# FFN down-projection: the change-over from the first to the second round of block products rewritten as one explicitly ordered section, with the weight-cutting helper and the row finish adjusted to match

A Trainium2 kernel in Tile, reviewed for correctness before it was run.

## The reference

~~~python
import math
import jax, jax.numpy as jnp
from jax import lax
import numpy as np
D_MODEL = 1024
BATCH = 1
SEQ = 512
DEPTH = 1
ATTN_HEAD_DIM = 64
ATTN_Q_HEADS = 16
ATTN_KV_HEADS = 2
ATTN_GROUP = ATTN_Q_HEADS // ATTN_KV_HEADS
ATTN_WIDTH = ATTN_Q_HEADS * ATTN_HEAD_DIM
ATTN_KV_WIDTH = ATTN_KV_HEADS * ATTN_HEAD_DIM
WINDOW = 128
ATTN_BLOCK = 128
HGRN_EXPAND = 128
HGRN_HEADS = D_MODEL // HGRN_EXPAND
HGRN_K = HGRN_EXPAND
HGRN_V = D_MODEL // HGRN_HEADS
HGRN_KEY_WIDTH = HGRN_HEADS * HGRN_K
HGRN_WIDTH = HGRN_HEADS * HGRN_V
CHUNK = 64
FFN_HIDDEN = -(-(8 * D_MODEL) // (3 * 256)) * 256
EPS = 1e-6
NEG_INF = -1e30
IN_SPLITS = (ATTN_WIDTH, ATTN_KV_WIDTH, ATTN_KV_WIDTH,
             HGRN_KEY_WIDTH, HGRN_KEY_WIDTH, HGRN_WIDTH, HGRN_WIDTH,
             D_MODEL, D_MODEL)
IN_WIDTH = sum(IN_SPLITS)
kernel_name = "hybrid_swa_sink_hgrn2_gated_block"
def rmsnorm(x, g):
    xf = x.astype(jnp.float32)
    y = xf * lax.rsqrt(jnp.mean(xf * xf, axis=-1, keepdims=True) + EPS)
    return (y * g.astype(jnp.float32)).astype(x.dtype)
def split_columns(p):
    idx = np.cumsum(np.array(IN_SPLITS))[:-1].tolist()
    return jnp.split(p, idx, axis=-1)
def sliding_window_sink_attention(q, k, v, sinks):
    B, S = q.shape[0], q.shape[1]
    nb = S // ATTN_BLOCK
    qb = q.reshape(B, nb, ATTN_BLOCK, ATTN_KV_HEADS, ATTN_GROUP, ATTN_HEAD_DIM)
    kb = k.reshape(B, nb, ATTN_BLOCK, ATTN_KV_HEADS, ATTN_HEAD_DIM)
    vb = v.reshape(B, nb, ATTN_BLOCK, ATTN_KV_HEADS, ATTN_HEAD_DIM)
    def with_prev(t):
        prev = jnp.concatenate([jnp.zeros_like(t[:, :1]), t[:, :-1]], axis=1)
        return jnp.concatenate([prev, t], axis=2)
    kw, vw = with_prev(kb), with_prev(vb)
    scale = 1.0 / math.sqrt(ATTN_HEAD_DIM)
    scores = jnp.einsum('bnqhgd,bnkhd->bnhgqk', qb, kw).astype(jnp.float32) * scale
    qi = jnp.arange(ATTN_BLOCK)[:, None]
    kj = jnp.arange(2 * ATTN_BLOCK)[None, :]
    rel = qi + ATTN_BLOCK - kj
    key_pos = jnp.arange(nb)[:, None, None] * ATTN_BLOCK - ATTN_BLOCK + kj[None]
    valid = (rel >= 0)[None] & (rel < WINDOW)[None] & (key_pos >= 0)
    scores = jnp.where(valid[None, :, None, None], scores, NEG_INF)
    sink = jnp.broadcast_to(
        sinks.astype(jnp.float32).reshape(1, 1, ATTN_KV_HEADS, ATTN_GROUP, 1, 1),
        scores.shape[:-1] + (1,))
    probs = jax.nn.softmax(jnp.concatenate([scores, sink], axis=-1), axis=-1)[..., :-1]
    out = jnp.einsum('bnhgqk,bnkhd->bnqhgd', probs.astype(v.dtype), vw)
    return out.reshape(B, S, ATTN_WIDTH)
def hgrn2_chunkwise(q, k, v, log_f):
    B, S, H, K = q.shape
    V = v.shape[-1]
    n = S // CHUNK
    def to_chunks(t):
        return t.reshape(B, n, CHUNK, H, t.shape[-1]).transpose(1, 0, 3, 2, 4)
    causal = jnp.tril(jnp.ones((CHUNK, CHUNK), dtype=bool))
    def step(state, inp):
        qc, kc, vc, gc = inp
        b = jnp.cumsum(gc, axis=2)
        b_mid = b[:, :, CHUNK // 2 - 1:CHUNK // 2]
        b_last = b[:, :, -1:]
        a = jnp.einsum('bhck,bhsk->bhcs', qc * jnp.exp(b - b_mid), kc * jnp.exp(b_mid - b))
        a = jnp.where(causal, a, 0.0)
        o = (jnp.einsum('bhcs,bhsv->bhcv', a, vc)
             + jnp.einsum('bhck,bhkv->bhcv', qc * jnp.exp(b), state))
        state = (jnp.exp(b_last)[:, :, 0, :, None] * state
                 + jnp.einsum('bhsk,bhsv->bhkv', kc * jnp.exp(b_last - b), vc))
        return state, o
    s0 = jnp.zeros((B, H, K, V), jnp.float32)
    _, o = lax.scan(step, s0, (to_chunks(q), to_chunks(k), to_chunks(v), to_chunks(log_f)))
    return o.transpose(1, 0, 3, 2, 4).reshape(B, S, H, V)
def hgrn2_branch(hq, hf, hi, hg, lb, norm_g):
    B, S = hq.shape[0], hq.shape[1]
    fp = hf.astype(jnp.float32)
    log_f = jnp.log(lb + (1.0 - lb) * jax.nn.sigmoid(fp))
    k = (1.0 - lb) * jax.nn.sigmoid(-fp)
    q = jax.nn.silu(hq.astype(jnp.float32))
    shp_k = (B, S, HGRN_HEADS, HGRN_K)
    o = hgrn2_chunkwise(q.reshape(shp_k), k.reshape(shp_k),
                        hi.astype(jnp.float32).reshape(B, S, HGRN_HEADS, HGRN_V),
                        log_f.reshape(shp_k))
    o = o * lax.rsqrt(jnp.mean(o * o, axis=-1, keepdims=True) + EPS)
    o = o.reshape(B, S, HGRN_WIDTH) * norm_g.astype(jnp.float32)
    o = o * jax.nn.sigmoid(hg.astype(jnp.float32))
    return o.astype(hq.dtype)
def setup_inputs(seed: int = 0) -> dict:
    key = jax.random.key(seed)
    ks = jax.random.split(key, 20)
    D, F = D_MODEL, FFN_HIDDEN
    nrm = lambda k, shape, fan_in: jax.random.normal(k, shape, jnp.float32) * fan_in ** -0.5
    gain = lambda k, shape: 1.0 + 0.05 * jax.random.normal(k, shape, jnp.float32)
    return {
        "x": jax.random.normal(ks[0], (BATCH, SEQ, D), jnp.float32),
        "norm_mix_g": gain(ks[1], (DEPTH, D)),
        "w_in": nrm(ks[2], (DEPTH, D, IN_WIDTH), D),
        "b_in": 0.01 * jax.random.normal(ks[3], (DEPTH, IN_WIDTH), jnp.float32),
        "attn_sinks": 0.5 * jax.random.normal(ks[4], (DEPTH, ATTN_Q_HEADS), jnp.float32),
        "hgrn_lb_logits": gain(ks[5], (DEPTH + 1, HGRN_KEY_WIDTH)),
        "hgrn_norm_g": gain(ks[6], (DEPTH, HGRN_WIDTH)),
        "w_branch_attn": nrm(ks[7], (DEPTH, ATTN_WIDTH, D), ATTN_WIDTH),
        "w_branch_hgrn": nrm(ks[8], (DEPTH, HGRN_WIDTH, D), HGRN_WIDTH),
        "w_out": nrm(ks[9], (DEPTH, D, D), D),
        "norm_ffn_g": gain(ks[10], (DEPTH, D)),
        "w_ffn_gate": nrm(ks[11], (DEPTH, D, F), D),
        "w_ffn_up": nrm(ks[12], (DEPTH, D, F), D),
        "w_ffn_down": nrm(ks[13], (DEPTH, F, D), F),
        "norm_final_g": gain(ks[14], (D,)),
    }
def reference(x, norm_mix_g, w_in, b_in, attn_sinks, hgrn_lb_logits, hgrn_norm_g,
              w_branch_attn, w_branch_hgrn, w_out, norm_ffn_g, w_ffn_gate, w_ffn_up,
              w_ffn_down, norm_final_g):
    lb_all = jnp.cumsum(jax.nn.softmax(hgrn_lb_logits.astype(jnp.float32), axis=0), axis=0)
    h = x
    for layer in range(DEPTH):
        u = rmsnorm(h, norm_mix_g[layer])
        p = jnp.einsum('bsd,de->bse', u, w_in[layer]) + b_in[layer]
        aq, ak, av, hq, hf, hi, hg, gate_a, gate_b = split_columns(p)
        y_attn = sliding_window_sink_attention(aq, ak, av, attn_sinks[layer])
        y_hgrn = hgrn2_branch(hq, hf, hi, hg, lb_all[layer], hgrn_norm_g[layer])
        ya = jnp.einsum('bse,ed->bsd', y_attn, w_branch_attn[layer])
        yb = jnp.einsum('bse,ed->bsd', y_hgrn, w_branch_hgrn[layer])
        merged = jax.nn.sigmoid(gate_a) * ya + jax.nn.sigmoid(gate_b) * yb
        h = h + jnp.einsum('bsd,de->bse', merged, w_out[layer])
        u = rmsnorm(h, norm_ffn_g[layer])
        z = (jax.nn.silu(jnp.einsum('bsd,df->bsf', u, w_ffn_gate[layer]))
             * jnp.einsum('bsd,df->bsf', u, w_ffn_up[layer]))
        h = h + jnp.einsum('bsf,fd->bsd', z, w_ffn_down[layer])
    return rmsnorm(h, norm_final_g)
_drawn_inputs = setup_inputs
def setup_inputs(seed=0):
    import zlib
    import numpy as np
    out = dict(_drawn_inputs(seed))
    spreads = {}
    factors = {'b_in': 5.456, 'attn_sinks': 8.0, 'hgrn_lb_logits': 8.0, 'hgrn_norm_g': 3.5}
    for name, (base, spread) in spreads.items():
        noise = np.random.default_rng([zlib.crc32(name.encode()), seed]).standard_normal(out[name].shape)
        drawn = base * np.exp(spread * noise) if base else spread * noise
        out[name] = __import__('jax').numpy.asarray(drawn.astype(out[name].dtype))
    for name, factor in factors.items():
        out[name] = (out[name] * factor).astype(out[name].dtype)
    return out
~~~

## The kernel before

This version passed the check below.

Parts that the change does not touch are left out, as marked.

~~~python
from contextlib import ExitStack, nullcontext
import concourse.bass as bass
import concourse.tile as tile
from concourse import mybir
from concourse._compat import with_exitstack
from concourse.masks import make_identity
F32 = mybir.dt.float32
F32R = mybir.dt.float32r
U32 = mybir.dt.uint32
AF = mybir.ActivationFunctionType
ALU = mybir.AluOpType
AX = mybir.AxisListType
P = 128
S = 512
NT = S // P
D = 1024
KD = D // P
HID = 2816
NF = HID // P
EPS = 1e-6
NEG = -1e30
C_K, C_V, C_HQ, C_HF, C_HI, C_HG, C_GA, C_GB = (
    1024, 1152, 1280, 2304, 3328, 4352, 5376, 6400)
NP = NF // 2
TAIL_P = 3
WARM = 28
AHEAD = 2
CST_PAD, TOP_PAD = 192, 480
class Weights:
    def __init__(self, tc, pool, units):
        self.tc, self.nc, self.pool = tc, tc.nc, pool
        self.units = units
        self.raw = {}
        self.grans = []
        for u, (kind, *_rest) in enumerate(units):
            self.grans += [(u, kind, 0), (u, kind, 1)]
        self.ready = {}
        self.done = 0
        self.pos = 0
        self.more, self.more_units = None, ()
        self.behind = []
    def load(self, u):
        if u >= len(self.units) or u in self.raw:
            return
        kind, w, c0 = self.units[u]
        if u in self.more_units and self.more is None:
            return
        pool = self.more if u in self.more_units else self.pool
        t = pool.tile([P, 2048], F32, tag="raw", bufs=2, name=f"raw{u}")
        if kind == "r1":
            self.nc.sync.dma_start(
                t.rearrange("p (f n) -> p f n", f=2),
                w[c0 * P:(c0 + 2) * P, :].rearrange("(f p) n -> p f n", p=P))
        elif kind == "r2":
            for i, r in enumerate(c0):
                self.nc.sync.dma_start(t[:, D * i:D * i + D], w[r * P:r * P + P, :])
        elif kind == "n":
            k0, n0 = c0
            self.nc.sync.dma_start(
                t.rearrange("p (k n) -> p k n", k=4),
                w[k0 * P:(k0 + 4) * P, n0:n0 + 512].rearrange("(k p) n -> p k n", p=P))
        else:
            self.nc.sync.dma_start(
                t.rearrange("p (k n) -> p k n", k=KD),
                w[:, c0:c0 + 256].rearrange("(k p) n -> p k n", p=P))
        self.raw[u] = t
    def load_half(self, u, half):
        kind, w, c0 = self.units[u]
        if u not in self.raw:
            self.raw[u] = self.pool.tile([P, 2048], F32, tag="raw", bufs=2, name=f"raw{u}")
        self.nc.sync.dma_start(
            self.raw[u].rearrange("p (k n) -> p k n", k=KD)[:, :, half * P:half * P + P],
            w[:, c0 + half * P:c0 + half * P + P].rearrange("(k p) n -> p k n", p=P))
    def split(self, i, pool=None, bufs=3, high=None, low=None, low_after=None):
        u, kind, half = self.grans[i]
        self.load(u)
        for v in range(u + 1, u + (4 if self.more else 2 if u else 1)):
            self.load(v)
        nc, raw = self.nc, self.raw[u]
        if kind == "c":
            src = raw.rearrange("p (k n) -> p k n", k=KD)[:, :, half * P:(half + 1) * P]
            shape = dict(k=KD)
        else:
            n = 256 if kind == "k" else 512
            src = raw[:, half * 1024:(half + 1) * 1024].rearrange("p (k n) -> p k n", n=n)
            shape = dict(n=n)
        size = 1024
        with ExitStack() as order:
            for ins in self.behind:
                order.enter_context(self.tc.issue_after(ins))
            self.cut(i, kind, u, half, raw, src, shape, pool or self.pool, bufs, high, low,
                     low_after)
    def cut(self, i, kind, u, half, raw, src, shape, pool, bufs, high, low, low_after):
        nc, size = self.nc, 1024
        if kind in ("r1", "r2"):
            self.sums(u, half, raw)
            if kind == "r1" and not half:
                src, size = src[:, 1:2, :], 512
        h = pool.tile([P, 1024], F32R, tag="wh", bufs=bufs, name=f"wh{i}")
        l = pool.tile([P, 1024], F32R, tag="wl", bufs=bufs, name=f"wl{i}")
        hv = h[:, 0:size].rearrange("p (k n) -> p k n", **shape)
        lv = l[:, 0:size].rearrange("p (k n) -> p k n", **shape)
        if high is None:
            nc.scalar.activation(hv, src, AF.Copy)
        else:
            high.tensor_copy(hv, src)
        with low_after or nullcontext():
            (low or nc.vector).tensor_tensor(lv, src, hv.bitcast(F32), ALU.subtract)
        self.ready[i] = (hv, lv)
        self.done = i + 1
    def sums(self, u, half, raw):
        kind, _, rows = self.units[u]
        x = [raw[:, 512 * i:512 * i + 512] for i in range(4)]
        add = lambda o, i0, i1: self.nc.vector.tensor_tensor(o, i0, i1, ALU.add)
        if kind == "r2":
            if rows[half] % 2 == 0:
                add(x[2 * half + 1], x[2 * half], x[2 * half + 1])
        elif not half:
            add(x[1], x[1], x[3])
        else:
            add(x[3], x[0], x[1])
            add(x[2], x[2], x[3])
    def get(self, limit=None):
        i = self.pos
        self.pos += 1
        last = min(i + AHEAD, len(self.grans) - 1 if limit is None else limit)
        while self.done <= last:
            self.split(self.done)
        return self.ready.pop(i)
@with_exitstack
def block_kernel(ctx: ExitStack, tc: tile.TileContext, x, norm_mix_g, w_in, b_in,
# ... lines 132 to 134 left out
    dve, pool_e, pe = nc.vector, nc.gpsimd, nc.tensor
    tables = dict(last=None)
    def raw_ins(ins):
        return getattr(ins, "ins", ins)
    def act(out_, in_, func, **kw):
        if func not in (AF.Sigmoid, AF.Exp, AF.Ln):
            return nc.scalar.activation(out_, in_, func, **kw)
        if tables["last"] is None:
            ins = nc.scalar.activation(out_, in_, func, **kw)
        else:
            with tc.issue_after(tables["last"]):
                ins = nc.scalar.activation(out_, in_, func, **kw)
        tables["last"] = raw_ins(ins)
        return ins
    tt, stt = dve.tensor_tensor, dve.scalar_tensor_tensor
    x2, out2 = x[0], out[0]
    w_in, w_ba, w_bh, w_out = w_in[0], w_branch_attn[0], w_branch_hgrn[0], w_out[0]
    w_g, w_u, w_d = w_ffn_gate[0], w_ffn_up[0], w_ffn_down[0]
    def newpool(name, side, space=None):
        kw = dict(space=space) if space is not None else {}
        kw["reuse_waits"] = "tile"
        return tc.alloc_tile_pool(name=name, bufs=1, side=side, **kw)
    units = [("c", w_in, C_K), ("c", w_in, 0)]
    for p in range(1, 4):
        units += [("c", w_in, 256 * p), ("c", w_in, C_GA + 256 * (p - 1))]
    units += [("c", w_in, C_GA + 768)]
    for p in range(4):
        units += [("k", w_in, C_HI + 256 * p), ("c", w_in, C_HF + 256 * p),
                  ("c", w_in, C_HQ + 256 * p), ("c", w_in, C_HG + 256 * p)]
    for p in range(4):
        units += [("c", w_ba, 256 * p)]
    units += [("c", w_in, C_GB), ("c", w_in, C_GB + 256)]
    for p in range(4):
        units += [("c", w_bh, 256 * p)]
        if p < 2:
            units += [("c", w_in, C_GB + 512 + 256 * p)]
    units += [("n", w_out, (k0, n0)) for n0 in (0, 512) for k0 in (0, 4)]
    ffn = []
    for p in range(NP):
        ffn += [("g", p)] + ([("d", p - 1)] if p else []) + [("u", p)]
    ffn += [("d", NP - 1)]
    for kind, p in ffn:
        units += [("r1", w_d, 2 * p) if kind == "d" else
                  ("c", w_g if kind == "g" else w_u, 256 * p)]
    rows2 = list(range(NF - 2 * TAIL_P))
    rows2 += list(range(NF - 2 * TAIL_P, NF, 2)) + list(range(NF - 2 * TAIL_P + 1, NF, 2))
    units += [("r2", w_d, tuple(rows2[i:i + 2])) for i in range(0, NF, 2)]
    cst = newpool("cst", "left")
    cst.tile([P, CST_PAD // 4], F32, name="pad")
    top = newpool("top", "right")
    top.tile([P, TOP_PAD // 4], F32, name="toppad")
    wpool = newpool("w", "left")
    upool = newpool("u", "left")
    W = Weights(tc, wpool, units)
    W.more_units = [len(units) - NP + q for q in range(NP) if q % 4 > 1]
    ident = cst.tile([P, P], F32, name="ident")
    make_identity(nc, ident)
    ones = cst.tile([P, P], F32, name="ones")
    dve.memset(ones, 1.0)
    neghalf = cst.tile([P, 16], F32, name="neghalf")
    dve.memset(neghalf, -0.5)
    low = cst.tile([P, P], F32, name="low")
    pool_e.affine_select(low, ones, pattern=[[-1, P]], compare_op=ALU.is_ge, fill=0.0,
                         base=0, channel_multiplier=1)
    up = cst.tile([P, P], F32, name="up")
    pool_e.affine_select(up, ones, pattern=[[1, P]], compare_op=ALU.is_ge, fill=0.0,
                         base=0, channel_multiplier=-1)
    low_m = low.bitcast(U32).unsqueeze(1).broadcast_to([P, NT, P])
    up_m = up.bitcast(U32).unsqueeze(1).broadcast_to([P, NT, P])
    uh = upool.tile([P, KD, S], F32R, name="uh")
    ul = upool.tile([P, KD, S], F32R, name="ul")
    hib = upool.tile([P, D], F32, name="hib")
    reset = upool.tile([P, S], F32, name="reset")
    dve.memset(reset, 1.0)
    dve.memset(reset.rearrange("p (a b) -> p a b", b=64)[:, :, 0:1], 0.0)
    spool = newpool("start", "right")
    psum = newpool("ps", "left", bass.MemoryType.PSUM)
    def ps1(shape, name):
        return psum.tile(shape, F32, tag="s1", bufs=3, name=name)
    def ps2(shape, name):
        return psum.tile(shape, F32, tag="s2", bufs=1, name=name)
    def psb(shape, name):
        return psum.tile(shape, F32, tag="big", bufs=3, name=name)
    xt = spool.tile([P, NT, D], F32, name="xt")
    rows = spool.tile([90, P], F32, name="rows")
    grow = spool.tile([8, P], F32, name="grow")
# ... lines 221 to 237 left out
    sinks = cst.tile([P, 16], F32, name="sinks")
# ... lines 239 to 243 left out
    prm = cst.tile([P, 90], F32, name="prm")
    g_mix = cst.tile([P, 8], F32, name="g_mix")
    def rms_scale(dst, ssq, n, tmp):
        dve.tensor_scalar(tmp, ssq, 1.0 / n, EPS, ALU.mult, ALU.add)
        pool_e.tensor_tensor(dst, tmp, neghalf[:, 0:tmp.shape[-1]], ALU.pow)
    ssq = spool.tile([P, NT], F32, name="ssq")
    rstd = spool.tile([P, NT], F32, name="rstd")
    def normalize(t):
        junk = spool.tile([P, D], F32, tag="junk", bufs=2, name="junk")
        act(junk, xt[:, t, :], AF.Square, accum_out=ssq[:, t:t + 1])
        rms_scale(rstd[:, t:t + 1], ssq[:, t:t + 1], D, ssq[:, t:t + 1])
        return raw_ins(dve.tensor_scalar(xt[:, t, :], xt[:, t, :], rstd[:, t:t + 1], None,
                                         ALU.mult))
    def transposed(half):
        xs = [ps1([P, 2, 256], "xs") for _ in range(3)] + [ps2([P, 4, 256], "xs")]
        views = [xs[j % 4][:, j // 4, :] for j in range(KD)]
        for t2 in range(2):
            t = 2 * half + t2
            if half == 0:
                normalize(t)
            for j in range(KD):
                pe.transpose(views[j][:, t2 * P:t2 * P + P], xt[:, t, j * P:(j + 1) * P],
                             ident)
        return views, xs[3][:, 2, 0:90]
    def split_u(half, views):
        hs = slice(half * 256, half * 256 + 256)
        for j in range(KD):
            ins = act(uh[:, j, hs], views[j], AF.Copy, scale=g_mix[:, j:j + 1])
            ins2 = stt(ul[:, j, hs], views[j], g_mix[:, j:j + 1], uh.bitcast(F32)[:, j, hs],
                ALU.mult, ALU.subtract)
        return raw_ins(ins), raw_ins(ins2)
    def project_half(ps, w, half):
        (wh, wl), hs = w, slice(half * 256, half * 256 + 256)
        for k in range(KD):
            pe.matmul(ps[:, hs], wh[:, k, :], uh[:, k, hs], start=k == 0, stop=False)
            pe.matmul(ps[:, hs], wh[:, k, :], ul[:, k, hs], start=False, stop=False)
        for k in range(KD):
            pe.matmul(ps[:, hs], wl[:, k, :], uh[:, k, hs], start=False, stop=k == KD - 1)
    pe.transpose(pg[:, 0:8], grow, ident[0:8, 0:8])
    copied = raw_ins(act(g_mix, pg[:, 0:8], AF.Copy))
    views, _ = transposed(0)
    W.split(0)
    with tc.issue_after(copied):
        W.split(1, low=pool_e)
    after_h, after_l = split_u(0, views)
    with tc.issue_after(after_h):
        for t in (2, 3):
            scaled_x = normalize(t)
    views, pp = transposed(1)
    psk, psv0 = psb([P, S], "ps_k"), psb([P, S], "ps_v")
    w0, w1 = W.get(limit=1), W.get(limit=1)
    project_half(psk, w0, 0)
    project_half(psv0, w1, 0)
    split_u(1, views)
    pe.transpose(pp, rows, ident[0:90, 0:90])
    dve.tensor_copy(prm, pp)
    with tc.issue_after(after_l):
        W.split(2, high=dve, low_after=tc.issue_after(scaled_x))
    w2 = W.get(limit=2)
    psq0 = ps1([P, S], "ps_q0")
    project_half(psq0, w2, 0)
    project_half(psk, w0, 1)
    project_half(psv0, w1, 1)
    project_half(psq0, w2, 1)
    g_ffn, g_hn, lg0, lg1 = prm[:, 58:66], prm[:, 66:74], prm[:, 74:82], prm[:, 82:90]
    sink8 = cst.tile([P, 16], F32, name="sink8")
    dve.tensor_scalar(sink8, sinks, 8.0, None, ALU.mult)
    spool.release()
    gpool = newpool("gates", "left")
    ypool = newpool("y", "right")
    h0 = newpool("h0", "right")
    h1 = newpool("h1", "right")
    ap = newpool("attn", "right")
    m1 = gpool.tile([P, KD, S], F32, name="m1")
    yh = ypool.tile([P, KD, S], F32R, tag="h", name="yh")
    yl = ypool.tile([P, KD, S], F32R, tag="l", name="yl")
    lb = cst.tile([P, 8], F32, name="lb")
    omlb = cst.tile([P, 8], F32, name="omlb")
    nhfb = cst.tile([P, 8], F32, name="nhfb")
    def lower_bounds():
        lmx = h1.tile([P, 8], F32, name="lmx")
        le = h1.tile([P, 16], F32, name="le")
        lsum = h1.tile([P, 8], F32, name="lsum")
        tt(lmx, lg0, lg1, ALU.max)
        tt(le[:, 0:8], lg0, lmx, ALU.subtract)
        tt(le[:, 8:16], lg1, lmx, ALU.subtract)
        act(le, le, AF.Exp)
        tt(lsum, le[:, 0:8], le[:, 8:16], ALU.add)
        dve.reciprocal(lsum, lsum)
        tt(lb, le[:, 0:8], lsum, ALU.mult)
        dve.tensor_scalar(omlb, lb, -1.0, 1.0, ALU.mult, ALU.add)
        dve.tensor_scalar(nhfb, prm[:, C_HF // P:C_HF // P + 8], -1.0, None, ALU.mult)
    def bias(col):
        return prm[:, col // P:col // P + 1]
    def mm3k(ps, wh, wl, ah, al, k):
        pe.matmul(ps, wh[:, k, :], ah[:, k, :], start=k == 0, stop=False)
        pe.matmul(ps, wh[:, k, :], al[:, k, :], start=False, stop=False)
        return raw_ins(pe.matmul(ps, wl[:, k, :], ah[:, k, :], start=False,
                                 stop=k == KD - 1))
    def mm3(ps, wh, wl, ah, al):
        for k in range(KD):
            mm3k(ps, wh, wl, ah, al, k)
            if k in (2, 5):
                yield
    def mm3n(ps, ah, al, t, wh, wl, k0, first, last, nk=4):
        ts = slice(t * P, (t + 1) * P)
        for k in range(nk):
# ... lines 351 to 360 left out
    khh = [ap.tile([P, S], F32R, name=f"khh{g}") for g in range(2)]
    kll = [ap.tile([P, S], F32R, name=f"kll{g}") for g in range(2)]
    vhl = [ap.tile([P, NT, P], F32R, name=f"vhl{g}") for g in range(2)]
# ... lines 364 to 372 left out
    vT = ap.tile([P, 2, S], F32, tag="yq", bufs=1, name="vT")[:, 0, :]
# ... lines 374 to 384 left out
    def evac_q(c):
        def go(ps):
            bq = bias(c)
            for par in range(2):
                q = ap.tile([P, S], F32R, tag="q", bufs=8, name="qst")
# ... lines 390 to 400 left out
    def scores(i, n):
# ... lines 402 to 412 left out
        st = ap.tile([P, 4, 129], F32, tag="S", bufs=2, name="st")
# ... lines 414 to 419 left out
        mx = ap.tile([P, 4], F32, tag="mx", bufs=2, name="mx")
        dve.tensor_reduce(mx, st, AX.X, ALU.max)
        dve.tensor_scalar(mx, mx, -0.125, None, ALU.mult)
        sm = ap.tile([P, 4], F32, tag="sm", bufs=2, name="sm")
# ... lines 424 to 430 left out
    def probs(i, n):
# ... lines 432 to 435 left out
        ph = ap.tile([P, 4, P], F32R, tag="ph", bufs=2, name="ph")
        pl = ap.tile([P, 4, P], F32R, tag="pl", bufs=2, name="pl")
# ... lines 438 to 441 left out
        else:
            cur, prev = [], []
            for nm, src in (("h", ph), ("l", pl)):
                c = ap.tile([P, 4, P], F32R, tag="c" + nm, bufs=1, name="c" + nm)
# ... lines 446 to 448 left out
                v = ap.tile([P, 4, P], F32R, tag="v" + nm, bufs=1, name="v" + nm)
# ... lines 450 to 456 left out
    def outputs(i, n):
        g = i // 2
        ns = slice(n * P, (n + 1) * P)
        if n == 0:
            yqs[i] = ap.tile([P, 2, S], F32, tag="yq", bufs=1, name="yq")
# ... lines 462 to 466 left out
        lo = ap.tile([64, 4, P], F32, tag="lo", bufs=1, name="lo")
# ... lines 468 to 476 left out
    def open_hgrn():
# ... lines 478 to 480 left out
        pools["of"] = pools["o"].tile([P, KD, S], F32, name="of")
        pools["aT"] = [pools["h"].tile([P, NT, P], F32, name=f"aT{i}") for i in range(2)]
# ... lines 483 to 490 left out
    def T(tag, shape=(P, S), bufs=1, pool=None):
        return (pool or pools["h"]).tile(list(shape), F32, tag=tag, bufs=bufs, name=tag)
# ... lines 493 to 530 left out
    def hgrn_prep(hd):
# ... lines 532 to 545 left out
        EB = b
# ... lines 547 to 556 left out
        KS, QS = e, EB
# ... lines 558 to 565 left out
    def hgrn_intra(hd):
# ... lines 567 to 576 left out
        A = pools["aT"][hd % 2]
# ... lines 578 to 601 left out
    def hgrn_outputs(hd):
        z = hd_state[hd]
        A = pools["aT"][hd % 2]
# ... lines 605 to 667 left out
    for _ in stream():
        for f, args in beside.pop(slot, ()):
            f(*args)
        slot += 1
# ... lines 672 to 674 left out
    pools["h"].release()
    h1.release()
    h0.release()
    mp = newpool("m", "right")
    ohlp = newpool("ohl", "right")
    oh = ohlp.tile([P, KD, S], F32R, name="oh")
    ol = ohlp.tile([P, KD, S], F32R, name="ol")
    for j in range(KD):
        act(oh[:, j, :], pools["of"][:, j, :], AF.Copy)
        tt(ol[:, j, :], pools["of"][:, j, :], oh.bitcast(F32)[:, j, :], ALU.subtract)
    def run(gen):
        for _ in gen:
            pass
    mh = ypool.tile([P, KD, S], F32R, tag="h", name="mh")
    ml = ypool.tile([P, KD, S], F32R, tag="l", name="ml")
    sgs = {}
    def evac_gb(j):
        def go(ps):
            sgs[j] = mp.tile([P, S], F32, tag="sg", bufs=4, name="sgm")
            act(sgs[j], ps, AF.Sigmoid, bias=bias(C_GB + P * j))
        return go
    def evac_yb(j):
        def go(ps):
            t = mp.tile([P, S], F32, tag="mt", bufs=2, name="mt")
            tt(t, ps, sgs[j], ALU.mult)
            tt(t, t, m1[:, j, :], ALU.add)
            act(mh[:, j, :], t, AF.Copy)
            tt(ml[:, j, :], t, mh.bitcast(F32)[:, j, :], ALU.subtract)
        return go
    for j in range(4):
# ... lines 705 to 714 left out
    upool.release()
    hpool = newpool("hn", "left")
    u2pool = newpool("u2", "left")
    rp = newpool("r", "right")
    hn = hpool.tile([P, NT, D], F32, name="hn")
    for t in range(NT):
        nc.sync.dma_start(hn[:, t, :], x2[t * P:(t + 1) * P, :])
    u2h = u2pool.tile([P, KD, S], F32R, name="u2h")
    R = u2pool.tile([P, S], F32, name="R")
    u2l = u2pool.tile([P, KD, S], F32R, name="u2l")
    sq2 = rp.tile([P, NT, 2], F32, name="sq2")
    for c in range(2):
        cs = slice(512 * c, 512 * c + 512)
        if c:
            last2 = ps2([P, 2, S], "ps_o2")
            pss = [ps1([P, S], "ps_o"), ps1([P, S], "ps_o"), last2[:, 0, :], last2[:, 1, :]]
        else:
            pss = [psb([P, S], "ps_o") for _ in range(3)] + [ps1([P, S], "ps_o")]
        for g in range(2):
            wh, wl = W.get()
            for t in range(NT):
                mm3n(pss[t], mh, ml, t, wh, wl, 2 * g, g == 0, False, 2)
        w2, w3 = W.get(), W.get()
        for t in range(NT):
            mm3n(pss[t], mh, ml, t, *w2, 4, False, False, 2)
            mm3n(pss[t], mh, ml, t, *w3, 6, False, True, 2)
        if c:
            px = [ps1([P, S], "px") for _ in range(3)] + [psb([P, S], "px")]
        else:
            px = [psb([P, S], "px") for _ in range(3)] + [ps1([P, S], "px")]
        def turn(t):
# ... lines 746 to 748 left out
        for t in range(NT):
            tt(hn[:, t, cs], pss[t], hn[:, t, cs], ALU.add)
            if c == 0 or t < NT - 1:
                turn(t)
            jk = rp.tile([P, S], F32, tag="jk", bufs=2, name="jk")
            act(jk, hn[:, t, cs], AF.Square, accum_out=sq2[:, t, c:c + 1])
        def split_u2(c=c, px=px):
            for jj in range(4):
                j = 4 * c + jj
                act(u2h[:, j, :], px[jj], AF.Copy, scale=g_ffn[:, j:j + 1])
                stt(u2l[:, j, :], px[jj], g_ffn[:, j:j + 1], u2h.bitcast(F32)[:, j, :],
                    ALU.mult, ALU.subtract)
        if c == 0:
            split_u2()
    first = []
    for a in range(2):
        wh, wl = W.get()
        first.append((psb([P, S], "ps_f"), wh, wl))
        for k in range(4):
            last_ins = mm3k(*first[a], u2h, u2l, k)
        if a == 0:
            with tc.issue_after(last_ins):
                turn(NT - 1)
            split_u2()
    sq = rp.tile([P, NT], F32, name="sq2s")
    dve.tensor_reduce(sq, sq2, AX.X, ALU.add)
    rstd2 = u2pool.tile([P, NT], F32, name="rstd2")
    rms_scale(rstd2, sq, D, sq)
    rp.release()
    ypool.release()
    zpool = newpool("z", "right")
    fp = newpool("f", "right")
    zh = zpool.tile([P, NP, 4, 256], F32R, name="zh")
    zl = zpool.tile([P, NP, 4, 256], F32R, name="zl")
    stream_end = len(W.grans) - 1 - 2 * TAIL_P
    def row_scale():
        diag = fp.tile([P, NT, P], F32, tag="zg", bufs=2, name="diag")
        for t in range(NT):
            dve.tensor_scalar(diag[:, t, :], ident, rstd2[:, t:t + 1], None, ALU.mult)
        bc = ps1([P, S], "ps_bc")
        pe.matmul(bc, ones, diag.rearrange("p t c -> p (t c)"), start=True, stop=True)
        dve.tensor_copy(R, bc)
    row_scale()
    for ps, wh, wl in first:
        for k in range(4, KD):
            mm3k(ps, wh, wl, u2h, u2l, k)
    banks = {}
    def open_banks():
        psum.release()
        psf = newpool("psf", "left", bass.MemoryType.PSUM)
        banks["g"] = lambda name: psf.tile([P, S], F32, tag="g", bufs=2, name=name)
        for n in ("s3y3", "a22y4", "s2y2"):
            banks[n] = [psf.tile([P, S], F32, name=f"{n}_{i}") for i in range(2)]
        return psf
    def fproject():
        if first:
            return first.pop(0)[0]
        if not banks:
            banks["pool"] = open_banks()
        wh, wl = W.get(limit=stream_end)
        ps = banks["g"]("ps_f")
        run(mm3(ps, wh, wl, u2h, u2l))
        return ps
    forms1, gates_of, z8s = {}, {}, {}
    def gate(p):
        gates_of[p] = []
        for a in range(2):
            zg = fp.tile([P, S], F32, tag="zg", bufs=2, name="zg")
            tt(zg, fproject(), R, ALU.mult)
            sg = fp.tile([P, S], F32, tag="sg", bufs=1, name="sgf")
            act(sg, zg, AF.Sigmoid)
            pool_e.tensor_tensor(zg, zg, sg, ALU.mult)
            pool_e.tensor_tensor(zg, zg, R, ALU.mult)
            gates_of[p].append(zg)
    def halves(v):
        return v.rearrange("p (a c) -> p a c", a=2)
    def up_(p):
        z8 = fp.tile([P, 8, 256], F32, tag="z8", bufs=1, name="z8")
        a12, n1, n4, a11, a22, s2, s3, a21 = (z8[:, i, :] for i in range(8))
        h1 = fp.tile([P, 3, 256], F32R, tag="h1", bufs=1, name="f1h")
        l1 = fp.tile([P, 3, 256], F32R, tag="l1", bufs=1, name="f1l")
        forms1[p] = h1, l1
        def place(a):
            dst = z8.rearrange("p (a b) c -> p a b c", a=2)[:, :, 0 if a else 3, :]
            tt(dst, halves(fproject()), halves(gates_of[p][a]), ALU.mult)
        place(0)
        tt(s3, a21, a11, ALU.subtract)
        if p < NP - 1:
            place(1)
            tt(n1, a21, a22, ALU.subtract)
            tt(s2, a11, n1, ALU.subtract)
            split_form(h1, l1, z8[:, 4:7, :])
        else:
            split_form(h1[:, 2], l1[:, 2], s3)
            place(1)
            split_form(h1[:, 0], l1[:, 0], a22)
            tt(n1, a21, a22, ALU.subtract)
            tt(s2, a11, n1, ALU.subtract)
            W.behind = [split_form(h1[:, 1], l1[:, 1], s2)]
        def rest():
            tt(n4, a12, s2, ALU.subtract)
            split_form(zh[:, p], zl[:, p], z8[:, 0:4, :])
        if p < NP - 1:
            rest()
        return rest
    def split_form(h, l, src):
        act(h, src, AF.Copy)
        return raw_ins(tt(l, src, h.bitcast(F32), ALU.subtract))
    def product(ps, ah, al, wh, wl, first, last):
        for i in range(2):
            ts = slice(i * P, (i + 1) * P)
            for n, (x, w) in enumerate(((ah, wh), (ah, wl), (al, wh))):
                pe.matmul(ps[i], x[:, ts], w, start=first and n == 0, stop=last and n == 2)
    def round1(p):
        h, l = forms1.pop(p)
        last = p == NP - 1
        first_r2 = len(W.grans) - NF
        ws = [W.get(limit=first_r2 if last else stream_end) for _ in range(2)]
        f = dict(a22y4=0, s2y2=1, s3y3=2)
        def one(n, w, b):
            product(banks[n], h[:, f[n]], l[:, f[n]], w[0][:, b], w[1][:, b], p == 0, last)
        one("s3y3", ws[0], 0)
        if last:
            acc["a11b11"] = [banks["g"](f"a11b11_{i}") for i in range(2)]
            acc["w"] = W.get(limit=first_r2)
            second("a11b11", 0, acc["w"])
        one("a22y4", ws[1], 0)
        one("s2y2", ws[1], 1)
    acc = {}
    form = dict(a12b21=0, n1y1=1, n4b22=2, a11b11=3)
    def second(n, p, w):
        b = int(n in ("n1y1", "n4b22"))
        product(acc[n], zh[:, p, form[n]], zl[:, p, form[n]], w[0][:, b], w[1][:, b],
                p == 0, False)
    rest = None
    for kind, p in ffn:
        left = dict(g=gate, u=up_, d=round1)[kind](p)
        rest = left or rest
    u2pool.release()
    sides = (slice(0, S), slice(S, D))
    def onto(t, side, src, op=ALU.add):
        dst = hn[:, t, sides[side]]
        return raw_ins(tt(dst, dst, src, op))
    evs = []
    for i in range(2):
        ev = fp.tile([P, S], F32, tag="zg", bufs=2, name="ev")
        last_copy = raw_ins(act(ev, banks["s3y3"][i], AF.Copy))
        evs.append(ev)
    W.behind.append(last_copy)
    for i in range(2):
        onto(2 + i, 0, banks["a22y4"][i])
    for i in range(2):
        onto(i, 1, banks["s2y2"][i])
        added = raw_ins(tt(evs[i], banks["s2y2"][i], evs[i], ALU.add))
    acc.update(n1y1=banks["s3y3"], a12b21=banks["a22y4"], n4b22=banks["s2y2"])
    wr = newpool("wr", "left")
    W.more = wr
    for p in range(NP - TAIL_P):
        w = W.get(limit=stream_end) if p else acc["w"]
        if p:
            second("a11b11", p, w)
        else:
            W.split(W.done)
            W.behind = [added]
            W.split(W.done)
            W.behind = []
        second("n1y1", p, w)
        w = W.get(limit=stream_end)
        second("a12b21", p, w)
        second("n4b22", p, w)
        if p == 1:
            for i in range(2):
                onto(2 + i, 1, evs[i])
                onto(2 + i, 0, evs[i], ALU.subtract)
        if p == 2:
            rest()
            fp.release()
            wd = newpool("wd", "left")
            dp = newpool("d", "right")
            gfin = dp.tile([P, D], F32, name="gfin")
            nc.sync.dma_start(gfin, norm_final_g.unsqueeze(0).broadcast_to([P, D]))
    for g in range(2 * TAIL_P):
        if g < 2:
            W.split(stream_end + 1 + g)
        else:
            W.split(stream_end + 1 + g, wd, 4)
    order = dict(last=None)
    def tail(n, i):
        with tc.issue_after(order["last"]) if order["last"] else nullcontext():
            for p in range(NP - TAIL_P, NP):
                g = stream_end + 1 + p - NP + TAIL_P + TAIL_P * (n in ("a12b21", "n4b22"))
                wh, wl = W.ready[g]
                b = int(n in ("n1y1", "n4b22"))
                ts = slice(i * P, (i + 1) * P)
                ah, al = zh[:, p, form[n], ts], zl[:, p, form[n], ts]
                for m, (x, w) in enumerate(((ah, wh), (ah, wl), (al, wh))):
                    ins = pe.matmul(acc[n][i], x, w[:, b], start=False,
                                    stop=p == NP - 1 and m == 2)
        order["last"] = raw_ins(ins)
        return acc[n][i]
    jks = {}
    def start_row(t):
        s2 = dp.tile([P, 5], F32, tag="s2", bufs=4, name="s2d")
        dve.memset(s2[:, 0:4], 0.0)
        dve.memset(s2[:, 4:5], EPS)
        jks[t] = s2
    def square(t, c, n=2):
        jk = dp.tile([P, S], F32, tag="jk", bufs=1, name="jkd")
        act(jk[:, 0:256 * n], hn[:, t, 256 * c:256 * (c + n)], AF.Square, scale=1.0 / 32.0,
            accum_out=jks[t][:, c:c + 1])
    def add_side(t, side, src, n=2):
        for c in range(2 * side, 2 * side + 2, n):
            cs = slice(c * 256, (c + n) * 256)
            o = (c % 2) * 256
            tt(hn[:, t, cs], src[:, o:o + 256 * n], hn[:, t, cs], ALU.add)
            square(t, c, n)
    def finish_row(t, late):
        y = hn[:, t, :]
        early, l0 = sides[1 - late], late * S
        ls, rest = slice(l0, l0 + 256), slice(l0 + 256, l0 + S)
        last = t == 1
        for hs in (early, ls if last else sides[late]):
            pool_e.tensor_tensor(y[:, hs], y[:, hs], gfin[:, hs], ALU.mult)
        s1 = dp.tile([P, 1], F32, tag="s1", bufs=4, name="s1d")
        dve.tensor_reduce(s1, jks[t], AX.X, ALU.add)
        r1 = dp.tile([P, 1], F32, tag="r1", bufs=4, name="r1d")
        pool_e.tensor_tensor(r1, s1, neghalf[:, 0:1], ALU.pow)
        act(y[:, early], y[:, early], AF.Copy, scale=r1)
        if last:
            dve.tensor_scalar(y[:, ls], y[:, ls], r1, None, ALU.mult)
            stt(y[:, rest], y[:, rest], r1, gfin[:, rest], ALU.mult, ALU.mult)
        else:
            act(y[:, sides[late]], y[:, sides[late]], AF.Copy, scale=r1)
        for q, hs in ((nc.scalar if last else nc.sync, early), (nc.sync, sides[late])):
            q.dma_start(out2[t * P:(t + 1) * P, hs], y[:, hs])
    for i in range(2):
        p1 = tail("a11b11", i)
        start_row(i)
        start_row(2 + i)
        v = dp.tile([P, S], F32, tag="v", bufs=2, name="v")
        act(v, p1, AF.Copy)
        onto(2 + i, 1, p1, ALU.subtract)
        onto(i, 1, p1, ALU.subtract)
        onto(i, 0, p1)
        y = hn[:, 2 + i, 0:S]
        pool_e.tensor_tensor(y, y, v, ALU.add)
        square(2 + i, 0)
    for i in range(2):
        w1 = tail("n1y1", i)
        add_side(2 + i, 1, w1)
        onto(i, 1, w1)
        finish_row(2 + i, 1)
    for i in range(2):
        add_side(i, 0, tail("a12b21", i))
        add_side(i, 1, tail("n4b22", i), 2 - i)
        finish_row(i, 1)
    for pl in (dp, zpool, top):
        pl.release()
    for pl in (wd, wr, hpool, wpool, cst):
        pl.release()
    banks["pool"].release()
_INS = ["x", "norm_mix_g", "w_in", "b_in", "attn_sinks", "hgrn_lb_logits", "hgrn_norm_g",
        "w_branch_attn", "w_branch_hgrn", "w_out", "norm_ffn_g", "w_ffn_gate", "w_ffn_up",
        "w_ffn_down", "norm_final_g"]
_OUTS = [((1, 512, 1024), "float32")]
def kernel(**inputs):
    import numpy as _np
    import concourse.bacc as _bacc
    import concourse.tile as _tile
    from concourse import mybir as _mybir
    from concourse.bass_utils import run_bass_kernel_spmd as _run
    nc = _bacc.Bacc("TRN2", target_bir_lowering=False, num_devices=1)
    arrays, args = {}, []
    for name in _INS:
        a = _np.ascontiguousarray(inputs[name])
        arrays[f"in_{name}_dram"] = a
        args.append(nc.dram_tensor(f"in_{name}_dram", a.shape, _mybir.dt.from_np(a.dtype),
                                   kind="ExternalInput").ap())
    for i, (shape, dtype) in enumerate(_OUTS):
        dt = _mybir.dt.from_np(_np.dtype(dtype))
        args.append(nc.dram_tensor(f"out_{i}_dram", shape, dt, kind="ExternalOutput").ap())
    with _tile.TileContext(nc, schedule_with_timeline_sim=True) as tc:
        block_kernel(tc, *args)
    r = _run(nc, [arrays], core_ids=[0])
    return r.results[0]["out_0_dram"]
~~~

## The change

The last FFN pair (`p = NP - 1`), the evacuation of the first-round banks, the second-round loop and the preparation of the tail weights are written out in the order in which DVE, ACT and PE should issue them, inside `tc.manual_schedule`. The first second-round weight is cut in two pieces: `b11h`/`b11l` early, so that the `a11b11` product fills PE while the last forms are made, and `y1h`/`y1l` later. The `s2y2` banks are copied out by ACT into `s2c`, so their additions onto `hn` and `evs` can wait until `p == 1`. The old `W.behind` ordering edges are removed, and one more row finish moves from ACT to DVE.

~~~diff
--- before.py
+++ after.py
@@ -26,10 +26,10 @@
 WARM = 28
 AHEAD = 2
 CST_PAD, TOP_PAD = 192, 480
 class Weights:
-    def __init__(self, tc, pool, units):
-        self.tc, self.nc, self.pool = tc, tc.nc, pool
+    def __init__(self, nc, pool, units):
+        self.nc, self.pool = nc, pool
         self.units = units
         self.raw = {}
         self.grans = []
         for u, (kind, *_rest) in enumerate(units):
@@ -37,9 +37,8 @@
         self.ready = {}
         self.done = 0
         self.pos = 0
         self.more, self.more_units = None, ()
-        self.behind = []
     def load(self, u):
         if u >= len(self.units) or u in self.raw:
             return
         kind, w, c0 = self.units[u]
@@ -84,19 +83,14 @@
             n = 256 if kind == "k" else 512
             src = raw[:, half * 1024:(half + 1) * 1024].rearrange("p (k n) -> p k n", n=n)
             shape = dict(n=n)
         size = 1024
-        with ExitStack() as order:
-            for ins in self.behind:
-                order.enter_context(self.tc.issue_after(ins))
-            self.cut(i, kind, u, half, raw, src, shape, pool or self.pool, bufs, high, low,
-                     low_after)
-    def cut(self, i, kind, u, half, raw, src, shape, pool, bufs, high, low, low_after):
-        nc, size = self.nc, 1024
+        size = 1024
         if kind in ("r1", "r2"):
             self.sums(u, half, raw)
             if kind == "r1" and not half:
                 src, size = src[:, 1:2, :], 512
+        pool = pool or self.pool
         h = pool.tile([P, 1024], F32R, tag="wh", bufs=bufs, name=f"wh{i}")
         l = pool.tile([P, 1024], F32R, tag="wl", bufs=bufs, name=f"wl{i}")
         hv = h[:, 0:size].rearrange("p (k n) -> p k n", **shape)
         lv = l[:, 0:size].rearrange("p (k n) -> p k n", **shape)
@@ -184,9 +178,9 @@
     top = newpool("top", "right")
     top.tile([P, TOP_PAD // 4], F32, name="toppad")
     wpool = newpool("w", "left")
     upool = newpool("u", "left")
-    W = Weights(tc, wpool, units)
+    W = Weights(nc, wpool, units)
     W.more_units = [len(units) - NP + q for q in range(NP) if q % 4 > 1]
     ident = cst.tile([P, P], F32, name="ident")
     make_identity(nc, ident)
     ones = cst.tile([P, P], F32, name="ones")
@@ -799,14 +793,14 @@
         banks["g"] = lambda name: psf.tile([P, S], F32, tag="g", bufs=2, name=name)
         for n in ("s3y3", "a22y4", "s2y2"):
             banks[n] = [psf.tile([P, S], F32, name=f"{n}_{i}") for i in range(2)]
         return psf
-    def fproject():
+    def fproject(limit=None):
         if first:
             return first.pop(0)[0]
         if not banks:
             banks["pool"] = open_banks()
-        wh, wl = W.get(limit=stream_end)
+        wh, wl = W.get(limit=limit or stream_end)
         ps = banks["g"]("ps_f")
         run(mm3(ps, wh, wl, u2h, u2l))
         return ps
     forms1, gates_of, z8s = {}, {}, {}
@@ -832,107 +826,125 @@
             dst = z8.rearrange("p (a b) c -> p a b c", a=2)[:, :, 0 if a else 3, :]
             tt(dst, halves(fproject()), halves(gates_of[p][a]), ALU.mult)
         place(0)
         tt(s3, a21, a11, ALU.subtract)
-        if p < NP - 1:
-            place(1)
-            tt(n1, a21, a22, ALU.subtract)
-            tt(s2, a11, n1, ALU.subtract)
-            split_form(h1, l1, z8[:, 4:7, :])
-        else:
-            split_form(h1[:, 2], l1[:, 2], s3)
-            place(1)
-            split_form(h1[:, 0], l1[:, 0], a22)
-            tt(n1, a21, a22, ALU.subtract)
-            tt(s2, a11, n1, ALU.subtract)
-            W.behind = [split_form(h1[:, 1], l1[:, 1], s2)]
-        def rest():
-            tt(n4, a12, s2, ALU.subtract)
-            split_form(zh[:, p], zl[:, p], z8[:, 0:4, :])
-        if p < NP - 1:
-            rest()
-        return rest
+        place(1)
+        tt(n1, a21, a22, ALU.subtract)
+        tt(s2, a11, n1, ALU.subtract)
+        split_form(h1, l1, z8[:, 4:7, :])
+        tt(n4, a12, s2, ALU.subtract)
+        split_form(zh[:, p], zl[:, p], z8[:, 0:4, :])
     def split_form(h, l, src):
         act(h, src, AF.Copy)
         return raw_ins(tt(l, src, h.bitcast(F32), ALU.subtract))
     def product(ps, ah, al, wh, wl, first, last):
         for i in range(2):
             ts = slice(i * P, (i + 1) * P)
             for n, (x, w) in enumerate(((ah, wh), (ah, wl), (al, wh))):
                 pe.matmul(ps[i], x[:, ts], w, start=first and n == 0, stop=last and n == 2)
+    f1 = dict(a22y4=0, s2y2=1, s3y3=2)
+    def first_round(n, p, w):
+        b = int(n == "s2y2")
+        h, l = forms1[p]
+        product(banks[n], h[:, f1[n]], l[:, f1[n]], w[0][:, b], w[1][:, b],
+                p == 0, p == NP - 1)
     def round1(p):
-        h, l = forms1.pop(p)
-        last = p == NP - 1
-        first_r2 = len(W.grans) - NF
-        ws = [W.get(limit=first_r2 if last else stream_end) for _ in range(2)]
-        f = dict(a22y4=0, s2y2=1, s3y3=2)
-        def one(n, w, b):
-            product(banks[n], h[:, f[n]], l[:, f[n]], w[0][:, b], w[1][:, b], p == 0, last)
-        one("s3y3", ws[0], 0)
-        if last:
-            acc["a11b11"] = [banks["g"](f"a11b11_{i}") for i in range(2)]
-            acc["w"] = W.get(limit=first_r2)
-            second("a11b11", 0, acc["w"])
-        one("a22y4", ws[1], 0)
-        one("s2y2", ws[1], 1)
+        ws = [W.get(limit=stream_end) for _ in range(2)]
+        first_round("s3y3", p, ws[0])
+        first_round("a22y4", p, ws[1])
+        first_round("s2y2", p, ws[1])
     acc = {}
     form = dict(a12b21=0, n1y1=1, n4b22=2, a11b11=3)
-    def second(n, p, w):
-        b = int(n in ("n1y1", "n4b22"))
-        product(acc[n], zh[:, p, form[n]], zl[:, p, form[n]], w[0][:, b], w[1][:, b],
-                p == 0, False)
-    rest = None
-    for kind, p in ffn:
-        left = dict(g=gate, u=up_, d=round1)[kind](p)
-        rest = left or rest
+    def second(n, p, wh, wl):
+        product(acc[n], zh[:, p, form[n]], zl[:, p, form[n]], wh, wl, p == 0, False)
+    for kind, p in ffn[:-2]:
+        dict(g=gate, u=up_, d=round1)[kind](p)
+    by_hand = ExitStack()
+    by_hand.enter_context(tc.manual_schedule(
+        engines={mybir.EngineType.DVE, mybir.EngineType.Activation, mybir.EngineType.PE}))
+    p = NP - 1
+    r0 = len(W.grans) - NF
+    z8 = fp.tile([P, 8, 256], F32, tag="z8", bufs=1, name="z8")
+    a12, n1, n4, a11, a22, s2, s3, a21 = (z8[:, i, :] for i in range(8))
+    h1 = fp.tile([P, 3, 256], F32R, tag="h1", bufs=1, name="f1h")
+    l1 = fp.tile([P, 3, 256], F32R, tag="l1", bufs=1, name="f1l")
+    forms1[p] = h1, l1
+    z42 = z8.rearrange("p (a b) c -> p a b c", a=2)
+    tt(z42[:, :, 3, :], halves(fproject()), halves(gates_of[p][0]), ALU.mult)
+    tt(s3, a21, a11, ALU.subtract)
+    split_form(h1[:, 2], l1[:, 2], s3)
+    ps = fproject(limit=r0 - 1)
+    raw = W.raw[W.grans[r0][0]]
+    b11h = fp.tile([P, 512], F32R, tag="b11h", bufs=1, name="b11h")
+    b11l = fp.tile([P, 512], F32R, tag="b11l", bufs=1, name="b11l")
+    split_form(b11h, b11l, raw[:, 0:512])
+    tt(z42[:, :, 0, :], halves(ps), halves(gates_of[p][1]), ALU.mult)
+    split_form(h1[:, 0], l1[:, 0], a22)
+    tt(n1, a21, a22, ALU.subtract)
+    tt(s2, a11, n1, ALU.subtract)
+    w0, w1 = W.get(limit=r0 - 1), W.get(limit=r0 - 1)
+    first_round("s3y3", p, w0)
+    evs = [fp.tile([P, S], F32, tag="zg", bufs=2, name="ev") for _ in range(2)]
+    act(evs[0], banks["s3y3"][0], AF.Copy)
+    split_form(h1[:, 1], l1[:, 1], s2)
+    acc["a11b11"] = [banks["g"](f"a11b11_{i}") for i in range(2)]
+    second("a11b11", 0, b11h, b11l)
+    first_round("a22y4", p, w1)
+    first_round("s2y2", p, w1)
     u2pool.release()
+    wr = newpool("wr", "left")
+    W.more = wr
     sides = (slice(0, S), slice(S, D))
     def onto(t, side, src, op=ALU.add):
         dst = hn[:, t, sides[side]]
         return raw_ins(tt(dst, dst, src, op))
-    evs = []
-    for i in range(2):
-        ev = fp.tile([P, S], F32, tag="zg", bufs=2, name="ev")
-        last_copy = raw_ins(act(ev, banks["s3y3"][i], AF.Copy))
-        evs.append(ev)
-    W.behind.append(last_copy)
+    W.sums(W.grans[r0][0], 0, raw)
+    W.split(r0 + 1)
+    y1h = wpool.tile([P, 1024], F32R, tag="wh", bufs=3, name="y1h")[:, 0:512]
+    y1l = wpool.tile([P, 1024], F32R, tag="wl", bufs=3, name="y1l")[:, 0:512]
+    split_form(y1h, y1l, raw[:, 512:1024])
+    act(evs[1], banks["s3y3"][1], AF.Copy)
     for i in range(2):
         onto(2 + i, 0, banks["a22y4"][i])
+    s2c = [fp.tile([P, S], F32, tag="sg", bufs=1, name="s2c"),
+           z8[:, 6:8, :].rearrange("p a c -> p (a c)")]
     for i in range(2):
-        onto(i, 1, banks["s2y2"][i])
-        added = raw_ins(tt(evs[i], banks["s2y2"][i], evs[i], ALU.add))
+        act(s2c[i], banks["s2y2"][i], AF.Copy)
     acc.update(n1y1=banks["s3y3"], a12b21=banks["a22y4"], n4b22=banks["s2y2"])
-    wr = newpool("wr", "left")
-    W.more = wr
+    W.pos = r0 + 1
     for p in range(NP - TAIL_P):
-        w = W.get(limit=stream_end) if p else acc["w"]
         if p:
-            second("a11b11", p, w)
-        else:
-            W.split(W.done)
-            W.behind = [added]
-            W.split(W.done)
-            W.behind = []
-        second("n1y1", p, w)
-        w = W.get(limit=stream_end)
-        second("a12b21", p, w)
-        second("n4b22", p, w)
+            wh, wl = W.get(limit=stream_end)
+            second("a11b11", p, wh[:, 0], wl[:, 0])
+            second("n1y1", p, wh[:, 1], wl[:, 1])
+        else:
+            W.split(r0 + 2)
+            second("n1y1", p, y1h, y1l)
+        wh, wl = W.get(limit=stream_end)
+        second("a12b21", p, wh[:, 0], wl[:, 0])
+        second("n4b22", p, wh[:, 1], wl[:, 1])
         if p == 1:
+            for i in range(2):
+                onto(i, 1, s2c[i])
+                tt(evs[i], s2c[i], evs[i], ALU.add)
+        if p == 2:
             for i in range(2):
                 onto(2 + i, 1, evs[i])
                 onto(2 + i, 0, evs[i], ALU.subtract)
-        if p == 2:
-            rest()
+        if p == 3:
+            tt(n4, a12, s2, ALU.subtract)
+            split_form(zh[:, NP - 1], zl[:, NP - 1], z8[:, 0:4, :])
             fp.release()
             wd = newpool("wd", "left")
             dp = newpool("d", "right")
             gfin = dp.tile([P, D], F32, name="gfin")
             nc.sync.dma_start(gfin, norm_final_g.unsqueeze(0).broadcast_to([P, D]))
-    for g in range(2 * TAIL_P):
+    for g in (0, 2, 1, 3, 4, 5):
         if g < 2:
             W.split(stream_end + 1 + g)
         else:
             W.split(stream_end + 1 + g, wd, 4)
+    by_hand.close()
     order = dict(last=None)
     def tail(n, i):
         with tc.issue_after(order["last"]) if order["last"] else nullcontext():
             for p in range(NP - TAIL_P, NP):
@@ -976,8 +988,10 @@
         act(y[:, early], y[:, early], AF.Copy, scale=r1)
         if last:
             dve.tensor_scalar(y[:, ls], y[:, ls], r1, None, ALU.mult)
             stt(y[:, rest], y[:, rest], r1, gfin[:, rest], ALU.mult, ALU.mult)
+        elif t == 0:
+            dve.tensor_scalar(y[:, sides[late]], y[:, sides[late]], r1, None, ALU.mult)
         else:
             act(y[:, sides[late]], y[:, sides[late]], AF.Copy, scale=r1)
         for q, hs in ((nc.scalar if last else nc.sync, early), (nc.sync, sides[late])):
             q.dma_start(out2[t * P:(t + 1) * P, hs], y[:, hs])
~~~

## The check

The check is the build for the chip, then a run in the instruction-level simulator with its race detector on. The run must end, and the outputs must be finite and agree with the reference within bounds. The ways it can end:

A. it passes
B. a data race: two accesses to the same memory (SBUF, PSUM or DRAM) that nothing orders, a PSUM bank conflict among them
C. a semaphore race: a wait that different increments can meet, or an increment or clear that is not ordered with a wait and can change what the wait sees
D. deadlock or hang: instructions wait on each other for ever, whether the build finds the cycle, the simulator stops, or the run times out
E. NaN or inf turns up in an output or on the way
F. wrong values: finite, but they differ from the reference by more than the check allows
G. a read of memory that was never written or still holds another tile's data, or an access out of bounds
H. the build refuses the kernel: no space, an operand or instruction that the hardware rules do not allow, or a check of the builder such as low-precision accumulation
I. the chip stops the program with an error

## The review, before the run

**Slots under a fixed order (highest risk).** DVE, ACT and PE now issue as traced. A first write traced before the last access of its slot's previous owner could therefore hang the build.

Unit numbers: the r2 units are 74..84, so `r0` = 148 and `stream_end` = 163. u10 owns granules 144–145 and d10 owns 146–147.

- `wh`/`wl`, 3 slots:
  - Granule 146 needs 143, which `round1(9)` used.
  - Granule 147 needs 144, whose matmuls are traced just before.
  - Granules 149, `y1h` and 150 take the slots of 145, 146 and 147. All three are consumed before `W.split(r0 + 1)`.
  - In trip 0, granule 151 needs the `y1` slot, and `second("n1y1", p, y1h, y1l)` is traced before that `W.get`.
  - Later granules each follow their predecessor's products. 164 and 165 take the slots of 161 and 162.
- `raw` in `wpool`, 2 slots, units 72, 73, 74, 75, 78, 79, 82, 83. Unit 74 is loaded by `split(146)`, so `W.raw[W.grans[r0][0]]` exists. Unit 78 is requested in `split(150)`, after every read of `raw` 74 (`b11`, `sums`, 149, `y1`).
- `raw` in `wr`, units 76, 77, 80, 81, 84. Each reuse follows both splits of the old unit. `W.more = wr` precedes the first request for 76.
- PSUM `g`, 2 banks. `a11b11_0` and `a11b11_1` follow the two `tt(z42[...])` reads of the u10 banks.
- `zg` (`evs`) follows both gate reads. `sg` (`s2c[0]`) follows gate 10. `z8`, `h1` and `l1` follow pair 9's use.

Every wait points backwards in the trace, so no cycle appears.

**Granule bookkeeping.** `fproject(limit=r0 - 1)` and the two limited gets stop at 147. `split(149)` sets `done` to 150, `split(150)` to 151, and `W.pos = r0 + 1`. Granule 148 is never requested, because `b11` and `y1` replace it. Trips 1..7 get 150..163. The tail reads 164..169, and all six are cut despite the order `(0, 2, 1, 3, 4, 5)`.

**Raw contents.** `b11` reads `raw[:, 0:512]`. `W.sums(..., 0, raw)` writes only `raw[:, 512:1024]`, and `y1` reads that afterwards. Row 1 is odd, so half 1 has no sum.

**Reuse inside z8.** `s2c[1]` overwrites rows 6 and 7 (`s3`, `a21`). Their last reads are the `h1[:, 2]` split and `n1`, both earlier in the trace. The work at `p == 3` needs rows 0..5 only, so `n4` and the `zh[:, NP - 1]` split are intact. `fp.release()` comes after the last use of `evs`, `s2c` and `z8`.

**PSUM banks.** Each accumulator is a full bank, eight in all. `s3y3` is copied to `evs`, `a22y4` is added to `hn`, and `s2y2` is copied to `s2c`, all before the `start=True` of the second round. Per the Trainium skill's PSUM page, that flag clears the bits for the whole bank in the written quadrants. Each bank holds one group, so nothing else is lost.

**Space.** `fp` grows by 4096 to 24576 bytes per partition. With `u2pool` (34848) that makes 59424 above the common pools. The later stage with `wr` + `wd` + `dp` takes 16384 + 32768 + 10624 = 59776, and it already fitted before the change. The new peak is 352 bytes below a proven one.

**Numerics.** The block form-to-weight pairing is unchanged: `first_round` uses column 1 only for `s2y2`. The signs onto `hn` are the same and only later. The row 0 finish multiplies by the same `r1` on DVE.

**Uninitialised reads.** Only 512 columns of the `y1` tiles are written, and only those are read.

**Names.** Rebinding `h1` at function level comes after the pool of that name was released. No `W.behind` or `self.tc` use remains in the code shown.

**Least trusted.** `tc.manual_schedule` itself: pools are opened and released inside it, and SP loads stay free while three engines are fixed. By trace order it closes, but the builder's own rules for such a section are not visible in the code.

A 0.72, B 0.04, C 0.01, D 0.10, E 0.01, F 0.03, G 0.02, H 0.06, I 0.01.

Forecast: A.

## The result

The version passed the check. It also gave the right result on a Trainium2 chip.

## Why

Taken as the change describes it, the section pins the three engines' orders as traced, so data waits point backwards. What could then close a cycle is a slot whose old owner is read later in the trace. No run with a part left out is shown, so every slip below is not run.

**Weight slots (`wh`/`wl`, 3 each).** Before the hand-over the owners are granules 145, 146 and 147. `fproject(limit=r0 - 1)` and the three `first_round` products after `w0, w1` read them, all traced before `W.split(r0 + 1)`. Granules 149, `y1h` and 150 then take their slots.

In trip 0, `second("n1y1", p, y1h, y1l)` stands before `wh, wl = W.get(limit=stream_end)`, whose look-ahead cuts granule 151. At that point 149 and 150 are unread, and the `y1` slot is the free one.

The slip would be to cut `y1h` after 149, 150 and 151. The waiter, ACT's first write of `y1h`, would stand before the `n1y1` product. The holder, the `a12b21` and `n4b22` reads of 149, would stand after that product on PE. `n1y1` needs `y1h`, and PE cannot pass it, so the build would find a cycle.

**Granule 148 is never cut as a granule.** There are 170 granules, `r0` is 148 and `stream_end` is 163. The limited gets stop at 147. Then `W.split(r0 + 1)` sets `done` to 150, and `W.pos = r0 + 1` skips 148.

Two slips lie close:
- With `limit=stream_end` on the two gets, the look-ahead would cut 148 and run `sums` on it. The explicit `W.sums(W.grans[r0][0], 0, raw)` would then add the first 512 columns to the second a second time, and `n1y1` would be finite and wrong.
- Without the `W.pos` line, trip 0 would look up a missing granule and tracing would stop.

**Raw unit 74.** `split_form(b11h, b11l, raw[:, 0:512])` reads columns that `sums` does not change. `split_form(y1h, y1l, raw[:, 512:1024])` is traced after `sums`. Unit 78, which takes this slot, is first requested in `W.split(r0 + 2)`, after every read.

**The overlay in `z8`.** `s2c[1]` is rows 6 and 7, which are `s3` and `a21`. Their last reads are `split_form(h1[:, 2], l1[:, 2], s3)` and `tt(n1, a21, a22, ALU.subtract)`, both traced earlier. It is one tile, so Tile orders the overwrite after them. The work at `p == 3` needs `a12`, `n1`, `a11` and `s2` in rows 0, 1, 3 and 5, and makes `n4` in row 2. An overlay on rows 4 and 5 would have destroyed `s2`, and the last pair's `n4` would be wrong.

**PSUM.** The second round reuses `s3y3`, `a22y4` and `s2y2` with `start` set at `p == 0`. Both `evs` copies, the `onto(2 + i, 0, ...)` additions and both `s2c` copies are traced before those products. The two `a11b11` banks follow the two `z42` evacuations. Each of the eight banks holds one open group.

**Values.** `s2c` holds what `banks["s2y2"]` held, so moving the additions to `p == 1` and `p == 2` changes when they run, and each row still gets the same terms in the same order. Each sign matches the old code.

The pass does not settle the builder's exact rules for `tc.manual_schedule`, nor whether any of these orders was close to failing. It also says nothing about speed.

## On a chip

This version also gave the right result on a Trainium2 chip, which the given result states. The Trainium skill's PSUM page says that two engines in one bank and quadrant at once end in an error status and mostly wrong data; the check looks for such accesses that nothing orders. Nothing shown says how closely the simulator's timing follows the chip's.

## The review in hindsight

The forecast was right. The deciding step was the slot count under fixed engine order: "In trip 0, granule 151 needs the `y1` slot, and `second("n1y1", p, y1h, y1l)` is traced before that `W.get`." That settles the slot count where the hand-cut pieces meet the look-ahead.

The granule bookkeeping, the rows under `s2c[1]` and the space comparison, 59424 against 59776 bytes, were also worked out with numbers and hold against the code.

One small gap remains. The review says "Granule 148 is never requested, because `b11` and `y1` replace it", and stops there. It does not note that the limits also keep `sums` from running twice on the same raw columns, which is a risk of wrong values that raises no error.

It left 0.10 on a deadlock and named `tc.manual_schedule` as least trusted, since its rules could not be read from the code. That was a fair reserve.

## What to carry to other kernels

When a scheduled section becomes a hand-ordered one, list each tag's slots and check that the last read of the old owner is traced before the first write of the new one. Count the look-ahead cuts as well as the named ones.

When a helper with side effects on its source, such as an in-place sum, is partly replaced by hand, check that the effect still runs exactly once and that each piece reads on the right side of it. When a scratch tile is overlaid, list the rows still needed later.
